# A change to a kernel

A Trainium2 kernel in Tile. Each change is traced through the code before it is run; then its result is given, and at the end why.

## The inputs

From the reference program:

~~~python
D_MODEL = 2048
BATCH = 1
SEQ = 256
DEPTH = 2
GRID_W = 64
CTX_LEN = 256
N_MIXERS = 2
N_RET_LAYERS = (DEPTH + 1) // 2
N_ATTN_LAYERS = DEPTH // 2
RET_HEADS = 8
RET_DK = D_MODEL // RET_HEADS
RET_DV = 2 * RET_DK
RET_CHUNK = 128
RET_QK_W = RET_HEADS * RET_DK
RET_V_W = RET_HEADS * RET_DV
RET_IN = 2 * RET_QK_W + 2 * RET_V_W
ATTN_HEADS = 16
ATTN_KV_HEADS = 4
ATTN_HEAD_DIM = D_MODEL // ATTN_HEADS
ATTN_GROUP = ATTN_HEADS // ATTN_KV_HEADS
WINDOW = 128
ATTN_BLOCK = 128
ATTN_Q_W = ATTN_HEADS * ATTN_HEAD_DIM
ATTN_KV_W = ATTN_KV_HEADS * ATTN_HEAD_DIM
ATTN_IN = 2 * ATTN_Q_W + 2 * ATTN_KV_W
ROPE_BASE = 10000.0
EPS = 1e-6
NEG_INF = -1e30
DEPTH_2 = 1
MEM_LEN = 256
HEAD_DIM = 128
MOBA_HEADS = 8
MOBA_BLOCK = 256
MOBA_TOPK = 3
MOBA_Q_CHUNK = 16
DIL_CONFIGS = ((128, 1), (512, 4), (2048, 16))
DIL_HEADS_PER_GROUP = 4
MEM_HEADS = 4
MEM_HEAD_DIM = 256
ROPE_THETA = 10000.0
RMS_EPS = 1e-6
NEG = -1e30
N_BRANCH = 3
W_A = MOBA_HEADS * HEAD_DIM
def setup_inputs(seed=0):
    out = dict(first_inputs(seed))
    for name, value in second_inputs(seed + 1).items():
        if name != "x":
            out[name + "_2"] = value
    return out
def setup_inputs(seed=0):
    import zlib
    import numpy as np
    out = dict(_drawn_inputs(seed))
    spreads = {}
    factors = {'ada_b': 5.337,
     'ret_norm_gain': 2.804,
     'attn_q_gain': 8.0,
     'attn_k_gain': 8.0,
     'attn_sink': 8.0,
     'norm_in_g_2': 6.421,
     'norm_mem_g_2': 8.0}
    for name, (base, spread) in spreads.items():
        noise = np.random.default_rng([zlib.crc32(name.encode()), seed]).standard_normal(out[name].shape)
        drawn = base * np.exp(spread * noise) if base else spread * noise
        out[name] = __import__('jax').numpy.asarray(drawn.astype(out[name].dtype))
    for name, factor in factors.items():
        out[name] = (out[name] * factor).astype(out[name].dtype)
    return out
~~~

## The kernel

This version passes the check below. Parts that the changes do not touch are left out, as marked.

~~~python
from collections import deque
from contextlib import ExitStack
import numpy as np
import concourse.bass as bass
import concourse.tile as tile
from concourse import mybir
from concourse._compat import with_exitstack
F16 = mybir.dt.float16
F32 = mybir.dt.float32
F32R = mybir.dt.float32r
AF = mybir.ActivationFunctionType
ALU = mybir.AluOpType
AX = mybir.AxisListType
P = 128
LOOK = 3
D = 2048
NT = 256
KT = D // P
EPS = 1e-6
NEG = -1e30
C_ID = 0
C_RROPE = 128
C_AROPE = C_RROPE + 1024
C_SROPE = C_AROPE + 512
C_MWIN = C_SROPE + 512
C_MCAUS = C_MWIN + 512
C_MDIL = C_MCAUS + 512
C_END = C_MDIL + 3 * 512
def _angles(n2, pos):
    inv = np.float32(10000.0) ** (-np.arange(n2, dtype=np.float32) / np.float32(n2))
    return pos.astype(np.float32)[:, None] * inv[None, :].astype(np.float32)
# ... lines 32 to 58 left out
    def mask(ok):
        return np.where(ok, f(0), f(NEG)).astype(f).reshape(P, -1)
# ... lines 61 to 71 left out
    def __init__(self, pieces):
        self.pieces = pieces
        self.raw = None
        self.left = 0
class Step:
    def __init__(self, unit, half, fn):
        self.unit, self.half, self.fn = unit, half, fn
        self.pre, self.post = [], []
        self.rate = 1
        self.w = None
@with_exitstack
def kernel_body(ctx: ExitStack, tc: tile.TileContext, A: dict, out: bass.AP, tap=None, stop=None):
    nc = tc.nc
    V, S, PE, G, SY = nc.vector, nc.scalar, nc.tensor, nc.gpsimd, nc.sync
    cp = ctx.enter_context(tc.tile_pool(name="cp", bufs=1))
    rg = ctx.enter_context(tc.tile_pool(name="rg", bufs=1))
    tp = ctx.enter_context(tc.tile_pool(name="tp", bufs=1))
    wp = ctx.enter_context(tc.tile_pool(name="wp", bufs=3))
    ps_g = ctx.enter_context(tc.tile_pool(name="ps_g", bufs=8, space=bass.MemoryType.PSUM))
    dp = ctx.enter_context(tc.tile_pool(name="dp", bufs=1, space=bass.MemoryType.DRAM))
    ctx.enter_context(tc.manual_schedule())
    cnt = [0]
    def nm(s):
        cnt[0] += 1
        return f"{s}_{cnt[0]}"
    def reg(i, shape, dt=F32):
        return rg.tile([P] + list(shape), dt, tag=f"c{i}", name=nm(f"c{i}"))
    def et(shape=(512,), dt=F32):
        return tp.tile([P] + list(shape), dt, tag="e", name=nm("e"), bufs=4)
    def bt(shape=(512,), dt=F32):
        return tp.tile([P] + list(shape), dt, tag="b", name=nm("b"), bufs=5)
    def rrt(shape, dt=F32):
        return tp.tile([P] + list(shape), dt, tag="rr", name=nm("rr"))
    def iot_(shape, dt=F32):
        return tp.tile([P] + list(shape), dt, tag="io", name=nm("io"))
    def st(shape):
        return tp.tile([P] + list(shape), F32, tag="s", name=nm("s"), bufs=12)
    def pg(shape=(512,)):
        return ps_g.tile([P] + list(shape), F32, tag="g", name=nm("g"))
    def pa(shape=(512,)):
        return ps_g.tile([P] + list(shape), F32, tag="g", name=nm("a"))
    def const(shape, name, dt=F32):
        return cp.tile([P] + list(shape), dt, tag=name, name=name)
    def f32(ap):
        return ap.bitcast(F32)
    def split(src, H, L):
        S.copy(H, src)
        V.tensor_sub(L, src, f32(H))
    def mm3(ps, a, b, start, stop):
        PE.matmul(ps, a[0], b[0], start=start, stop=False)
        PE.matmul(ps, a[0], b[1], start=False, stop=False)
        PE.matmul(ps, a[1], b[0], start=False, stop=stop)
    bgq = deque()
    steps = []
    def pump(n):
        while n and bgq:
            try:
                next(bgq[0])
                n -= 1
            except StopIteration:
                bgq.popleft()
    def drain():
        while bgq:
            pump(1)
    flags = set()
    def drain_until(flag):
        while flag not in flags:
            pump(1)
    def ada_unit(W, r0, c0, fn):
        steps.append(Step(Unit([(0, 512, W[r0 : r0 + 512, c0 : c0 + 512])]), None, fn))
    def gemm(W, units, cols, mode, prov, done, nt=2, interleave=None, each=None, narrow=False):
        box = {}
        mine = []
        nm_ = 4 if mode == "B" else nt
        nk = 4 * len(units)
        pack = 2 if mode == "B" and narrow else 1
        def make(hs, u, half):
            def fn(wH, wL):
                if hs == 0:
                    box["ps"] = []
                for m in range(nm_):
                    if hs == 0:
                        if pack == 1:
                            box["ps"].append(pg())
                        elif m % 2 == 0:
                            bank = pg([2, NT])
                            box["ps"] += [bank[:, 0], bank[:, 1]]
                    ps = box["ps"][m]
                    head, tail = m % pack == 0, m % pack == pack - 1
                    for q in range(2):
                        kt = 4 * u + 2 * half + q
                        first = hs == 0 and q == 0
                        last = hs * 2 + q == nk - 1
                        if mode == "B":
                            w = (wH[:, q, m * P : m * P + P], wL[:, q, m * P : m * P + P])
                            pieces = prov(kt)
                            for H, L, o, n in pieces:
                                mm3(ps[:, o : o + n], w, (H, L), first and head and o == 0, last and tail and o == pieces[-1][2])
                        else:
                            mm3(ps, prov(kt, m), (wH[:, q], wL[:, q]), first, last)
                if hs * 2 + 2 == nk:
                    done(box["ps"])
            return fn
        hs = 0
        for u in units:
            un = Unit([(o, n, W[u * 512 : u * 512 + 512, c0 : c0 + n]) for o, (c0, n) in _offs(cols)])
            for half in range(2):
                s = Step(un, half, make(hs, u, half))
                steps.append(s)
                mine.append(s)
                hs += 1
                if each:
                    each()
            if interleave:
                interleave()
        return mine
    def _offs(cols):
        o, r = 0, []
        for c0, n in cols:
            r.append((o, (c0, n)))
            o += n
        return r
# ... lines 194 to 197 left out
    def rows(t, r0, ap, n, eng=G):
        eng.dma_start(t[r0 : r0 + n, :], ap.rearrange("(r p) -> r p", p=P))
# ... lines 200 to 248 left out
    def gen_vectors():
        tv2 = pa([2, P])
        PE.transpose(tv2[:, 0, 0:98], v2[0:98, :], ident[0:98, 0:98])
        PE.transpose(tv2[:, 1, 0:80], v3[0:80, :], ident[0:80, 0:80])
        V.tensor_copy(vec2, tv2[:, 0, 0:98])
        V.tensor_copy(vec1[:, 16:96], tv2[:, 1, 0:80])
        yield
    def gen_decay():
        a0, a1, a2, a3 = et([16]), et([16]), et([16]), et([16])
        V.tensor_scalar(a0, lg, -1.0, None, op0=ALU.mult)
        V.tensor_tensor(a0, a0, lg, op=ALU.max)
        S.activation(a0, a0, AF.Exp, scale=-1.0)
        V.tensor_scalar(a1, a0, 2.0, None, op0=ALU.add)
        V.reciprocal(a1, a1)
        V.tensor_tensor(a0, a0, a1, op=ALU.mult)
        V.tensor_tensor(a1, a0, a0, op=ALU.mult)
        V.tensor_scalar(a2, a1, 1.0 / 15, 1.0 / 13, op0=ALU.mult, op1=ALU.add)
        for k in (11, 9, 7, 5, 3, 1):
            V.tensor_tensor(a2, a2, a1, op=ALU.mult)
            V.tensor_scalar(a2, a2, 1.0 / k, None, op0=ALU.add)
        V.tensor_tensor(a2, a2, a0, op=ALU.mult)
        V.tensor_scalar(a3, lg, 0.0, None, op0=ALU.min)
        V.scalar_tensor_tensor(lg, a2, -2.0, a3, op0=ALU.mult, op1=ALU.add)
        yield
    mods = [[const([KT, 2], f"mod{l}{j}") for j in range(3)] for l in range(2)]
    def ada_chunk(l, c, after=None):
        box = {}
        W = A["ada_w"][l]
# ... lines 277 to 315 left out
    mkD = dp.tile([8, P, NT], F32, name="mkD")
    mvD = dp.tile([2, P, 1024], F32, name="mvD")
    xD = dp.tile([4, P, 4, 512], F32, name="xD")
    yD = dp.tile([8, P, 4, 512], F32, name="yD")
    x1D = dp.tile([2, P, 8, NT], F32, name="x1D")
    mH = [reg(12, [8, NT], F32R), reg(13, [8, NT], F32R)]
    mL = [reg(14, [8, NT], F32R), reg(15, [8, NT], F32R)]
    def row_sums(tile_, q):
        for k in range(4):
            j = et()
            S.activation(j, tile_[:, k * 512 : k * 512 + 512], AF.Square, accum_out=q[:, k : k + 1])
    def row_rstd(r, q, n):
        t = st([n])
        V.tensor_reduce(t, q, axis=AX.X, op=ALU.add)
        S.activation(t, t, AF.Sqrt, scale=1.0 / D, bias=epsb)
        V.reciprocal(r, t)
# ... lines 332 to 347 left out
    def mem_T(f):
        ps = pa([NT])
        for t in range(2):
            PE.transpose(ps[:, t * P : t * P + P], nat[t][:, f * P : f * P + P], ident)
        H, L = mH[f // 8][:, f % 8], mL[f // 8][:, f % 8]
        S.activation(H, ps, AF.Copy, scale=memg[:, f : f + 1])
        V.scalar_tensor_tensor(L, ps, memg[:, f : f + 1], f32(H), op0=ALU.mult, op1=ALU.subtract)
    def gen_mem():
        q = const([2, 4], "mq")
        for t in range(2):
            row_sums(nat[t], q[:, t])
            yield
        row_rstd(rcm, q, 2)
        yield
        yield from spread_rows(rbm, rcm, 2)
        yield
# ... lines 364 to 387 left out
    def gen_h(j):
        xH[j] = reg(j, [4, 512], F32R)
        xL[j] = reg(4 + j, [4, 512], F32R)
        sh, sc, _ = mods[0]
        for k in range(4):
            kt = 4 * j + k
            t = et()
            V.tensor_tensor(t, xT[j][:, k], rb0, op=ALU.mult)
            for i in range(2):
                h = t[:, i * NT : i * NT + NT]
                V.tensor_scalar(h, h, sc[:, kt, i : i + 1], sh[:, kt, i : i + 1], op0=ALU.mult, op1=ALU.add)
            split(t, xH[j][:, k], xL[j][:, k])
            if k == 3:
                flags.add(f"h{j}")
            yield
    MK = {}
    def mem_k(c):
        def done(ps):
            if c == 0:
                MK["k"] = reg(4, [8, NT])
            for m in range(4):
                V.tensor_tensor(MK["k"][:, c * 4 + m], ps[m], rbm, op=ALU.mult)
            if c == 1:
                G.dma_start(mkD.rearrange("f p t -> p f t"), MK["k"])
        return dict(
            W=A["w_mem_kv_2"][0], cols=[(c * 512, 512)], mode="B",
            prov=lambda kt: [(mH[kt // 8][:, kt % 8], mL[kt // 8][:, kt % 8], 0, NT)], done=done, narrow=True,
        )
    def mem_v(c):
        def done(ps):
            e = reg(5 if c == 0 else 12, [2, 512])
            for m in range(2):
                S.activation(e[:, m], ps[m], AF.Copy, scale=rcm[:, m : m + 1])
            G.dma_start(mvD[:, :, c * 512 : c * 512 + 512].rearrange("m p c -> p m c"), e)
        return dict(
            W=A["w_mem_kv_2"][0], cols=[(1024 + c * 512, 512)], mode="A",
# ... lines 424 to 428 left out
        )
    rW = A["ret_w_in"][0]
    iot = iot_([4, 384], F16)
    G.dma_start(iot.rearrange("p a b -> p (a b)"), A["iota"])
    def load_rrope():
        R["rope"] = rrt([2, 2, NT])
        G.dma_start(R["rope"].rearrange("p a b c -> p (a b c)"), A["consts"][:, C_RROPE : C_RROPE + 1024])
    def xprov(kt):
        return [(xH[kt // 4][:, kt % 4], xL[kt // 4][:, kt % 4], 0, 512)]
    def xprovA(kt, m):
        return (
            xH[kt // 4][:, kt % 4, m * P : m * P + P],
            xL[kt // 4][:, kt % 4, m * P : m * P + P],
        )
    R = {}
    def ret_qk_done(h):
        def done(ps):
            qkH = R["qkH"] = reg(8, [4, 512], F32R)
            qkL = R["qkL"] = reg(9, [4, 512], F32R)
            for m in range(4):
                e = et([2, NT])
                sw, raw = e[:, 0], e[:, 1]
                S.copy(sw[0:64], ps[m][64:128, 0:NT])
                S.copy(sw[64:128], ps[m][0:64, 0:NT])
                V.tensor_tensor(raw, ps[m][:, 0:NT], R["rope"][:, 0, m % 2], op=ALU.mult)
                V.tensor_tensor(sw, sw, R["rope"][:, 1, m % 2], op=ALU.mult)
                V.tensor_tensor(raw, raw, sw, op=ALU.add)
                S.copy(qkH[:, m, NT:512], ps[m][:, NT:512])
                V.tensor_sub(qkL[:, m, NT:512], ps[m][:, NT:512], f32(qkH[:, m, NT:512]))
                split(raw, qkH[:, m, 0:NT], qkL[:, m, 0:NT])
            bgq.append(ret_S(h))
        return done
    def ret_v_done(h):
        def done(ps):
            R["vH"] = reg(10, [4, 512], F32R)
            R["vL"] = reg(11, [4, 512], F32R)
            for m in range(4):
                split(ps[m], R["vH"][:, m], R["vL"][:, m])
            bgq.append(ret_PV(h))
        return done
    def ret_g_done(h):
        def done(ps):
            sg = R["sg"] = reg(12, [4, 512])
            for m in range(4):
                S.activation(sg[:, m], ps[m], AF.Silu)
            bgq.append(ret_Y(h))
        return done
    def ret_S(h):
        qkH, qkL = R["qkH"], R["qkL"]
        E = bt([384])
        G1 = bt([384])
        G2 = bt([384])
        V.tensor_scalar(E, iot[:, 0], lg[:, h : h + 1], None, op0=ALU.mult)
        V.scalar_tensor_tensor(E, iot[:, 1], lg[:, 8 + h : 9 + h], E, op0=ALU.mult, op1=ALU.add)
        S.activation(E, E, AF.Exp)
        S.activation(G1, iot[:, 2], AF.Exp, scale=lg[:, h : h + 1])
        S.activation(G2, iot[:, 3], AF.Exp, scale=lg[:, 8 + h : 9 + h])
        V.tensor_tensor(G1, G1, G2, op=ALU.add)
        yield
        PH = R["PH"] = reg(14, [1536], F32R)
        PL = R["PL"] = reg(15, [1536], F32R)
        for t in range(2):
            u0 = P - P * t
            ps = pa()
            for d in range(2):
                k0 = NT + t * P
                mm3(
                    ps,
                    (qkH[:, 2 + d, k0 : k0 + P], qkL[:, 2 + d, k0 : k0 + P]),
                    (qkH[:, d], qkL[:, d]),
                    d == 0,
                    d == 1,
                )
            raw = bt()
            V.scalar_tensor_tensor(raw[:, 0:NT], ps[:, 0:NT], 0.0625, G1[:, u0 : u0 + NT], op0=ALU.mult, op1=ALU.mult)
            V.scalar_tensor_tensor(raw[:, NT:512], ps[:, NT:512], 0.0625, E[:, u0 : u0 + NT], op0=ALU.mult, op1=ALU.mult)
            split(raw, PH[:, t * 512 : t * 512 + 512], PL[:, t * 512 : t * 512 + 512])
            yield
        ps = pa([2, NT])
        for t in range(2):
            for d in range(2):
                mm3(
                    ps[:, t],
                    (qkH[:, 2 + d, t * P : t * P + P], qkL[:, 2 + d, t * P : t * P + P]),
                    (qkH[:, d, 0:NT], qkL[:, d, 0:NT]),
                    d == 0,
                    d == 1,
                )
        raw = bt()
        for t in range(2):
            u0 = P - P * t
            V.scalar_tensor_tensor(raw[:, t * NT : t * NT + NT], ps[:, t], 0.0625, E[:, u0 : u0 + NT], op0=ALU.mult, op1=ALU.mult)
        split(raw, PH[:, 1024:1536], PL[:, 1024:1536])
        yield
    def sum_bc(acc, n, w, r=None):
        aH, aL = bt([w], F32R), bt([w], F32R)
        split(acc, aH, aL)
        yield
        ps = pa([w])
        PE.matmul(ps, ones, aH, start=True, stop=False)
        PE.matmul(ps, ones, aL, start=False, stop=True)
        r = bt([w]) if r is None else r
        S.activation(r, ps, AF.Sqrt, scale=1.0 / n, bias=epsb)
        V.reciprocal(r, r)
        return r
    def ret_PV(h):
        vH, vL, PH, PL = R["vH"], R["vL"], R["PH"], R["PL"]
        o = R["o"] = reg(13, [4, 512])
        acc = None
        for j in range(4):
            ps = pa()
            for t in range(2):
                mm3(
                    ps,
                    (vH[:, 2 + t, j * P : j * P + P], vL[:, 2 + t, j * P : j * P + P]),
                    (PH[:, t * 512 : t * 512 + 512], PL[:, t * 512 : t * 512 + 512]),
                    t == 0,
                    False,
                )
            for t in range(2):
                c = 1024 + t * NT
                mm3(
                    ps[:, 0:NT],
                    (vH[:, t, j * P : j * P + P], vL[:, t, j * P : j * P + P]),
                    (PH[:, c : c + NT], PL[:, c : c + NT]),
                    False,
                    t == 1,
                )
            S.copy(o[:, j], ps)
            sq = bt()
            S.activation(sq, ps, AF.Square)
            if acc is None:
                acc = sq
            else:
                V.tensor_tensor(acc, acc, sq, op=ALU.add)
            yield
        R["r"] = yield from sum_bc(acc, 512, 512)
        yield
    def ret_Y(h):
        o, r, sg = R["o"], R["r"], R["sg"]
        for j in range(4):
            V.scalar_tensor_tensor(o[:, j], o[:, j], retg[:, h * 4 + j : h * 4 + j + 1], r, op0=ALU.mult, op1=ALU.mult)
            V.tensor_tensor(o[:, j], o[:, j], sg[:, j], op=ALU.mult)
            if j % 2:
                yield
        G.dma_start(yD[h], o)
        yield
    def at(step, fn):
        step.pre.append(fn)
    ada0 = [ada_chunk(0, c) for c in range(12)]
    ada1 = [ada_chunk(1, c) for c in range(12)]
    bgq.append(gen_vectors())
    bgq.append(gen_mem())
    def spread(queue):
        def f(n=1):
            for _ in range(n):
                if queue:
                    queue.popleft()()
        return f
    def queue_h(j):
        bgq.append(gen_h(j))
    def x_load(t):
        SY.dma_start(xn[t], A["x" if t < 2 else "ctx"][0, (t % 2) * P : (t % 2) * P + P, :])
    aq = deque(f for c in (4, 0, 5, 1, 6, 2, 7, 3) for f in ada0[c])
    sp = spread(aq)
    mine = []
    for kw in (mem_k(0), mem_k(1), mem_v(0), mem_v(1)):
        mine += gemm(units=range(4), interleave=sp, **kw)
    for t in range(4):
        at(mine[3 + 2 * t], lambda t=t: x_load(t))
    at(mine[15], lambda: bgq.append(gen_x()))
    at(mine[18], lambda: queue_h(0))
    steps[-1].post.append(lambda: queue_h(1))
    part = {}
    def part_out(name, region):
        def done(ps):
            t = part[name] = reg(region, [4, 512])
            for m in range(4):
                S.copy(t[:, m], ps[m])
        return done
    def part_in(name, done):
        def f(ps):
            for m in range(4):
                V.tensor_tensor(ps[m], ps[m], part[name][:, m], op=ALU.add)
            done(ps)
        return f
    def qk_cols(h):
        return [(h * 256, 256), (2048 + h * 256, 256)]
    def v_cols(h):
        return [(4096 + h * 512, 512)]
    def g_cols(h):
        return [(8192 + h * 512, 512)]
    sp(2)
    s2 = len(steps)
    w2_first = steps[s2 - 2].unit
    gemm(rW, range(0, 2), qk_cols(0), "B", xprov, part_out("qk", 13), each=lambda: sp(2))
    at(steps[s2], drain)
    steps[s2 + 8].post.append(lambda: queue_h(2))
    gemm(rW, range(0, 2), v_cols(0), "A", xprovA, part_out("v", 12), nt=4, each=lambda: sp(2))
    steps[-2].post.append(lambda: (queue_h(3), bgq.append(gen_decay())))
    s3 = len(steps)
    w2_last = steps[-1].unit
    gemm(rW, range(2, 4), qk_cols(0), "B", xprov, part_in("qk", ret_qk_done(0)))
    def spill_x():
        for j in range(4):
            G.dma_start(xD[j], xT[j])
    at(steps[s3], lambda: (drain_until("h2"), spill_x()))
    at(steps[s3 + 2], lambda: (drain_until("h3"), drain(), load_rrope()))
    gemm(rW, range(2, 4), v_cols(0), "A", xprovA, part_in("v", ret_v_done(0)), nt=4)
    adaq = deque(x for c in ada0[8:12] + ada1 for x in c)
    sp = spread(adaq)
    for h in range(8):
        if h:
            gemm(rW, range(4), qk_cols(h), "B", xprov, ret_qk_done(h), interleave=sp)
            gemm(rW, range(4), v_cols(h), "A", xprovA, ret_v_done(h), nt=4, interleave=sp)
        gemm(rW, range(4), g_cols(h), "B", xprov, ret_g_done(h), interleave=sp)
    oW = A["ret_w_out"][0]
    yH, yL = [None] * 4, [None] * 4
    X1 = {}
    ystage = deque()
    def yprov(kt):
        h = (kt // 4) % 4
        return [(yH[h][:, kt % 4], yL[h][:, kt % 4], 0, 512)]
    def y_load(kt):
        e = (rrt if (kt // 2) % 2 == 0 else iot_)([2, 512])
        G.dma_start(e, yD[kt // 4][:, kt % 4 : kt % 4 + 2])
        ystage.append(e)
    def y_split(kt):
        h, j = (kt // 4) % 4, kt % 4
        if j == 0:
            yH[h] = reg(h, [4, 512], F32R)
            yL[h] = reg(4 + h, [4, 512], F32R)
        split(ystage.popleft(), yH[h][:, j : j + 2], yL[h][:, j : j + 2])
    def y_prefetch(base, kt0):
        gem = [s for s in steps if s.half is not None]
        for i in range(8):
            kt = kt0 + 2 * i
            b = gem[gem.index(base) + i - 2]
            at(b, lambda kt=kt: y_split(kt))
            b = gem[gem.index(base) + i - 4]
            b.post.append(lambda kt=kt: y_load(kt))
    def x1_alloc():
        drain()
        X1["l"] = [reg(8, [8, NT]), reg(9, [8, NT])]
        X1["c"] = [reg(10, [8, NT]), reg(11, [8, NT])]
        for q in range(4):
            f0 = (q % 2) * 4
            G.dma_start(X1["l"][q // 2][:, f0 : f0 + 4], xD[q][:, :, 0:NT])
            G.dma_start(X1["c"][q // 2][:, f0 : f0 + 4], xD[q][:, :, NT:512])
    gt0 = mods[0][2]
    def out0_done(c, half):
        def done(ps):
            xs = {k: [X1[k][(c * 4 + m) // 8][:, (c * 4 + m) % 8] for m in range(4)] for k in "lc"}
            def add(i, k):
                for m in range(4):
                    f = c * 4 + m
                    V.scalar_tensor_tensor(
                        xs[k][m], ps[m][:, i * NT : i * NT + NT], gt0[:, f, i : i + 1], xs[k][m], op0=ALU.mult, op1=ALU.add
                    )
            def sums(i, k):
                if c == 0 and i == 0:
                    X1["acc"] = bt([2, NT])
                for m in range(4):
                    a = X1["acc"][:, i]
                    if c + m == 0:
                        S.activation(a, xs[k][m], AF.Square)
                    else:
                        sq = et([NT])
                        S.activation(sq, xs[k][m], AF.Square)
                        V.tensor_tensor(a, a, sq, op=ALU.add)
            add(0, "l")
            if half and c == 3:
                sqrt_table()
                sums(0, "l")
                g = h1_norm(0, "l")
                next(g)
                add(1, "c")
                for _ in g:
                    pass
                for kt in range(4):
                    h1_make(kt, 0, "l")
                sums(1, "c")
                for i in range(2):
                    G.dma_start(x1D[i], X1["l"][i])
                bgq.append(h1_norm(1, "c"))
            else:
                add(1, "c")
                if half:
                    sums(0, "l")
                    sums(1, "c")
        return done
    def sqrt_table():
        d_ = st([1])
        S.activation(d_, epsb, AF.Sqrt)
    for half in range(2):
        for c in range(4):
            mine = gemm(oW, range(4 * half, 4 * half + 4), [(c * 512, 512)], "B", yprov, out0_done(c, half), interleave=sp)
            if c == 0:
                y_prefetch(mine[0], 16 * half)
                if half == 0:
                    at(mine[6], x1_alloc)
    while adaq:
        adaq.popleft()()
    aW = A["attn_w_in"][0]
    h1 = {}
    SCALE = P ** -0.5
    def h1_norm(i, k):
        if i == 0:
            h1["r"] = bt([2, NT])
            h1["H"], h1["L"] = {}, {}
        o = 4 * i
        h1["H"][k] = [reg(o, [8, NT], F32R), reg(o + 1, [8, NT], F32R)]
        h1["L"][k] = [reg(o + 2, [8, NT], F32R), reg(o + 3, [8, NT], F32R)]
        yield from sum_bc(X1["acc"][:, i], D, NT, h1["r"][:, i])
        yield
    def h1_make(kt, i, k):
        sh, sc, _ = mods[1]
        h = et([NT])
        V.tensor_tensor(h, X1[k][kt // 8][:, kt % 8], h1["r"][:, i], op=ALU.mult)
        V.tensor_scalar(h, h, sc[:, kt, i : i + 1], sh[:, kt, i : i + 1], op0=ALU.mult, op1=ALU.add)
        split(h, h1["H"][k][kt // 8][:, kt % 8], h1["L"][k][kt // 8][:, kt % 8])
    def h1p(kt):
        return [
            (h1["H"][k][kt // 8][:, kt % 8], h1["L"][k][kt // 8][:, kt % 8], i * NT, NT) for i, k in enumerate("lc")
        ]
    def h1pl(kt):
        return h1p(kt)[:1]
    def h1pA(kt, m):
        k = "lc"[m // 2]
        s = slice((m % 2) * P, (m % 2) * P + P)
        return (h1["H"][k][kt // 8][:, kt % 8, s], h1["L"][k][kt // 8][:, kt % 8, s])
    T = {}
    def rope_sw(dst, src, w):
        for a in range(0, P, 2 * w):
            S.copy(dst[a : a + w], src[a + w : a + 2 * w])
            S.copy(dst[a + w : a + 2 * w], src[a : a + w])
    def at_k_done(ps):
        kr = T["kr"] = reg(9, [4, 512])
        for m in range(4):
            S.copy(kr[:, m], ps[m])
        bgq.append(at_k())
    def at_k():
        kr = T["kr"]
        kH = T["kH"] = reg(12, [4, 512], F32R)
        kL = T["kL"] = reg(13, [4, 512], F32R)
        for m in range(4):
# ... lines 775 to 778 left out
            yield
            e = et([2, NT])
            rope_sw(e[:, 0], kr[:, m, 0:NT], 32)
            k = kr[:, m, 0:NT]
            V.tensor_tensor(e[:, 0], e[:, 0], T["rope"][:, 1], op=ALU.mult)
            V.tensor_tensor(k, k, T["rope"][:, 0], op=ALU.mult)
            V.tensor_tensor(k, k, e[:, 0], op=ALU.add)
            split(kr[:, m], kH[:, m], kL[:, m])
            yield
    def at_v_done(ps):
        T["vH"] = reg(14, [4, 512], F32R)
        T["vL"] = reg(15, [4, 512], F32R)
        for m in range(4):
            split(ps[m], T["vH"][:, m], T["vL"][:, m])
        bgq.append(at_core(0))
    def at_q_done(g):
        def done(ps):
            drain()
            if g == 0:
                rm = rrt([2, 2, NT])
                T["rope"], T["mask"] = rm[:, 0], rm[:, 1]
                G.dma_start(T["rope"].rearrange("p a b -> p (a b)"), A["consts"][:, C_AROPE : C_AROPE + 512])
                G.dma_start(T["mask"].rearrange("p a b -> p (a b)"), A["consts"][:, C_MWIN : C_MWIN + 512])
            T["go"] = reg(8, [2, 4, NT])
            qr = T["qr"] = reg(10, [2, 4, NT])
            for m in range(4):
                S.activation(qr[:, 0, m], ps[m][:, 0:NT], AF.Copy, scale=qgain)
                S.activation(qr[:, 1, m], ps[m][:, 0:NT], AF.Square)
            if g:
                bgq.append(at_prep(g))
                bgq.append(at_core(g))
        return done
    def at_prep(g):
        qr = T["qr"]
        sq = reg(11, [2, 4, NT], F32R)
        for i in range(2):
            s = slice(2 * i, 2 * i + 2)
            split(qr[:, 1, s], sq[:, 0, s], sq[:, 1, s])
        yield
        yield
        ps = pa([NT])
        for h in range(4):
            for i in range(2):
                PE.matmul(ps[0:32], sel[:, 32 - h : 64 - h], sq[:, i, h], start=h + i == 0, stop=h + i == 4)
        e = et([NT])
        S.copy(e[0:32], ps[0:32])
        sw = [et([2, NT]), et([2, NT])]
        for i in range(2):
            s = slice(2 * i, 2 * i + 2)
            rope_sw(sw[i], qr[:, 0, s], 32)
        yield
        ps = pa([2, 32])
        for t in range(2):
            PE.transpose(ps[:, t], e[0:32, t * P : t * P + P], ident[0:32, 0:32])
        rq = st([2, 4])
        S.activation(rq, ps[:, :, 0:4], AF.Sqrt, scale=1.0 / P, bias=epsb)
        V.reciprocal(rq, rq)
        V.tensor_scalar(rq, rq, SCALE, None, op0=ALU.mult)
        yield
        qHL = reg(11, [2, 4, NT], F32R)
        for h in range(4):
            w = sw[h // 2][:, h % 2]
            q = qr[:, 0, h]
            G.tensor_tensor(w, w, T["rope"][:, 1], op=ALU.mult)
            G.tensor_tensor(q, q, T["rope"][:, 0], op=ALU.mult)
            G.tensor_tensor(q, q, w, op=ALU.add)
            if h % 2:
                s = slice(h - 1, h + 1)
                split(qr[:, 0, s], qHL[:, 0, s], qHL[:, 1, s])
        yield
        T["q"], T["rq"] = qHL, rq
        yield
# ... lines 851 to 864 left out
    def attend(nh, qf, kf, vf, nk, nd, scale, mask, sink, of, ptreg, d=2):
# ... lines 866 to 872 left out
        def scores(h):
# ... lines 874 to 901 left out
            if sink is not None:
                V.tensor_scalar(nmx, mx, sinkb[:, sink(h) : sink(h) + 1], -1.0, op0=ALU.max, op1=ALU.mult)
            else:
                V.tensor_scalar(nmx, mx, -1.0, None, op0=ALU.mult)
            sm[h], mxs[h] = s, nmx
        def softmax(h):
            s, nmx = sm[h], mxs.pop(h)
            sm_, rc = st([2]), st([2])
            for i in range(2):
                S.activation(s[i], s[i], AF.Exp, bias=nmx[:, i : i + 1], accum_out=sm_[:, i : i + 1])
            if sink is not None:
                es = st([2])
                S.activation(es, nmx, AF.Exp, bias=sinkb[:, sink(h) : sink(h) + 1])
                V.tensor_tensor(sm_, sm_, es, op=ALU.add)
            V.reciprocal(rc, sm_)
            for i in range(2):
                V.tensor_scalar(s[i], s[i], rc[:, i : i + 1], None, op0=ALU.mult)
        def transposes(h):
            s = sm.pop(h)
            t = pt2[h % 2]
            for k0 in range(0, nkt, 2):
                ps = pa([2, NT])
                for kk in range(2):
                    for i in range(2):
                        PE.transpose(ps[:, kk, i * P : i * P + P], s[i][:, (k0 + kk) * P : (k0 + kk) * P + P], ident)
                split(ps, t[:, 0, k0 : k0 + 2], t[:, 1, k0 : k0 + 2])
            pts[h] = t
        def values(h):
            t = pts.pop(h)
            ps = pa([2, NT])
            for j in range(nd):
                for k in range(nkt):
                    v = vf(h, k) if nd == 1 else vf(h, k, j)
                    mm3(ps[:, j], v, (t[:, 0, k], t[:, 1, k]), k == 0, k == nkt - 1)
            for j in range(nd):
                S.copy(of(h, j), ps[:, j])
# ... lines 938 to 948 left out
    def at_g_done(g):
        def done(ps):
            for m in range(4):
                S.activation(T["go"][:, 0, m], ps[m][:, 0:NT], AF.Silu)
            bgq.append(at_y(g))
        return done
    def at_y(g):
        if g == 0:
            Y1["H"] = [reg(4, [8, NT], F32R), reg(5, [8, NT], F32R)]
            Y1["L"] = [reg(6, [8, NT], F32R), reg(7, [8, NT], F32R)]
        o = T["go"][:, 1]
        for i in range(2):
            s = slice(2 * i, 2 * i + 2)
            V.tensor_tensor(o[:, s], o[:, s], T["go"][:, 0, s], op=ALU.mult)
            f = g * 4 + 2 * i
            split(o[:, s], Y1["H"][f // 8][:, f % 8 : f % 8 + 2], Y1["L"][f // 8][:, f % 8 : f % 8 + 2])
            yield
    def at_g(g):
        gemm(aW, range(4), [(3072 + g * 512, 512)], "B", h1pl, at_g_done(g), narrow=True)
    def at_q(g):
        return gemm(aW, range(4), [(g * 512, 512)], "B", h1pl, at_q_done(g), narrow=True)
    mine = at_q(0)
    mine += gemm(aW, range(4), [(2048, 512)], "B", h1p, at_k_done)
    for i in range(6):
        for q in range(2):
            at(mine[i], lambda kt=4 + 2 * i + q: h1_make(kt, 0, "l"))
    at(mine[3], drain)
    for i in range(8):
        for q in range(2):
            at(mine[3 + i], lambda kt=2 * i + q: h1_make(kt, 1, "c"))
    mine[10].post.append(lambda: bgq.append(at_prep(0)))
    gemm(aW, range(4), [(2560, 512)], "A", h1pA, at_v_done, nt=4)
    at_g(0)
    for g in range(1, 4):
        at_q(g)
        at_g(g)
    X2 = {}
    def y1p(kt):
        return [(Y1["H"][kt // 8][:, kt % 8], Y1["L"][kt // 8][:, kt % 8], 0, NT)]
    gt1 = mods[1][2]
    def out1_done(c):
        def done(ps):
            if c == 0:
                drain()
                X2["T"] = [reg(12, [8, NT]), reg(13, [8, NT])]
                for i in range(2):
                    G.dma_start(X2["T"][i], x1D[i])
                X2["H"] = [reg(0, [8, NT], F32R), reg(1, [8, NT], F32R)]
                X2["L"] = [reg(2, [8, NT], F32R), reg(3, [8, NT], F32R)]
            for m in range(4):
                f = c * 4 + m
                x = X2["T"][f // 8][:, f % 8]
                V.scalar_tensor_tensor(x, ps[m][:, 0:NT], gt1[:, f, 0:1], x, op0=ALU.mult, op1=ALU.add)
                H, L = X2["H"][f // 8][:, f % 8], X2["L"][f // 8][:, f % 8]
                S.activation(H, x, AF.Copy, scale=ing[:, f : f + 1])
                V.scalar_tensor_tensor(L, x, ing[:, f : f + 1], f32(H), op0=ALU.mult, op1=ALU.subtract)
            for m in range(4):
                f = c * 4 + m
                x = X2["T"][f // 8][:, f % 8]
                sq = et([NT]) if f else bt([NT])
                S.activation(sq, x, AF.Square)
                if f == 0:
                    X2["acc"] = sq
                else:
                    V.tensor_tensor(X2["acc"], X2["acc"], sq, op=ALU.add)
            if c == 3:
                bgq.append(x2_norm())
        return done
    def x2_norm():
        rb = X2["rb"] = cp.tile([P, NT], F32, tag="cT", name="rb2")
# ... lines 1019 to 1039 left out
        V.tensor_reduce(r, q, axis=AX.X, op=ALU.add)
# ... lines 1041 to 1045 left out
    for c in range(4):
        mine = gemm(pW, range(4), [(c * 512, 512)], "B", y1p, out1_done(c), narrow=True)
        if c == 0:
            at(mine[6], drain)
    bW = A["w_in_2"][0]
    def h2p(kt):
        return [(X2["H"][kt // 8][:, kt % 8], X2["L"][kt // 8][:, kt % 8], 0, NT)]
    def h2pA(kt, m):
        s = slice(m * P, m * P + P)
        return (X2["H"][kt // 8][:, kt % 8, s], X2["L"][kt // 8][:, kt % 8, s])
    B = {}
    def rope_done(name, region):
        def done(ps):
            if name == "q":
                drain()
            t = B[name] = reg(region, [2, 4, NT], F32R)
            bgq.appendleft(rope_evac(ps, t))
        return done
# ... lines 1064 to 1077 left out
    def v2_done(name, region, then=None):
        def done(ps):
            t = B[name] = reg(region, [2, 2, 512], F32R)
            for m in range(2):
                H, L = t[:, 0, m], t[:, 1, m]
                rc = X2["rc"][:, m : m + 1]
                S.activation(H, ps[m], AF.Copy, scale=rc)
                V.scalar_tensor_tensor(L, ps[m], rc, f32(H), op0=ALU.mult, op1=ALU.subtract)
            if then:
                then()
        return done
    def gate_done(func, name, then=None):
        def done(ps):
            if func == AF.Sigmoid:
                drain()
            t = B[name] = iot_([4, NT])
            for m in range(4):
                V.tensor_tensor(t[:, m], ps[m][:, 0:NT], X2["rb"], op=ALU.mult)
            for m in range(0, 4, 2):
                S.activation(t[:, m : m + 2], t[:, m : m + 2], func)
            if then:
                then()
        return done
    def load_mask(o):
        m = B["mask"] = X2["mask"]
        G.dma_start(m.rearrange("p a b -> p (a b)"), A["consts"][:, o : o + 512])
    def gen_mul_y(z, oname, H, L):
        o = B[oname]
        for i in range(2):
            s = slice(2 * i, 2 * i + 2)
            V.tensor_tensor(o[:, s], o[:, s], B[z][:, s], op=ALU.mult)
            split(o[:, s], H(s), L(s))
            yield
    DS, DV = [None] * 3, [None] * 3
    def dil_scores(g):
        q, k = B["q"], B["k"]
        load_mask(C_MDIL + g * 512)
        s = DS[g] = reg(6 + g, [4, 2, NT])
        for h in range(4):
            ps = pa([2, NT])
            for i in range(2):
                mm3(ps[:, i], (q[:, 0, h, i * P : i * P + P], q[:, 1, h, i * P : i * P + P]), (k[:, 0, h], k[:, 1, h]), True, True)
            V.scalar_tensor_tensor(s[:, h], ps, SCALE, B["mask"], op0=ALU.mult, op1=ALU.add)
            yield
    def dil_core():
# ... lines 1123 to 1141 left out
        def transposes(h):
            PH, PL = pts[h] = reg(9, [6, NT], F32R), reg(12, [6, NT], F32R)
            for g in range(3):
                ps = pa([2, NT])
                for k in range(2):
                    for i in range(2):
                        PE.transpose(ps[:, k, i * P : i * P + P], DS[g][:, h, i, k * P : k * P + P], ident)
                split(ps, PH[:, 2 * g : 2 * g + 2], PL[:, 2 * g : 2 * g + 2])
        def values(h):
            PH, PL = pts.pop(h)
# ... lines 1152 to 1171 left out
    def dil_fin():
        yb = B["yb"] = reg(10, [2, 4, NT], F32R)
        yield from gen_mul_y("zb", "do", lambda s: yb[:, 0, s], lambda s: yb[:, 1, s])
# ... lines 1175 to 1178 left out
        def setv(g=g):
            DV[g] = B[f"v{g}"]
# ... lines 1181 to 1183 left out
    def qm_done(c):
        def done(ps):
            drain()
            t = B["q"] = reg(11, [2, 4, NT], F32R)
            for m in range(4):
                e = et([NT])
                V.tensor_tensor(e, ps[m][:, 0:NT], X2["rb"], op=ALU.mult)
                split(e, t[:, 0, m], t[:, 1, m])
            bgq.append(mem_core(c))
        return done
# ... lines 1194 to 1219 left out
    def mem_fin(c):
        if c == 0:
            B["ymH"], B["ymL"] = reg(8, [8, NT], F32R), reg(9, [8, NT], F32R)
        yield from gen_mul_y(
            "z", "o",
            lambda s: B["ymH"][:, 4 * c + s.start : 4 * c + s.stop],
            lambda s: B["ymL"][:, 4 * c + s.start : 4 * c + s.stop],
        )
# ... lines 1228 to 1246 left out
    def moba_fin(c):
        if c == 0:
            B["yaH"], B["yaL"] = reg(6, [8, NT], F32R), reg(7, [8, NT], F32R)
        yield from gen_mul_y(
            "z", "o",
            lambda s: B["yaH"][:, 4 * c + s.start : 4 * c + s.stop],
            lambda s: B["yaL"][:, 4 * c + s.start : 4 * c + s.stop],
        )
    for c in range(2):
        gemm(bW, range(4), [(c * 512, 512)], "B", h2p, rope_done("q", 11), narrow=True)
        gemm(bW, range(4), [(1024 + c * 512, 512)], "B", h2p, rope_done("k", 12), narrow=True)
        gemm(bW, range(4), [(2048 + c * 512, 512)], "A", h2pA, v2_done("v", 13, lambda c=c: bgq.append(moba_core(c))))
        gemm(bW, range(4), [(3072 + c * 512, 512)], "B", h2p, gate_done(AF.Silu, "z", lambda c=c: bgq.append(moba_fin(c))), narrow=True)
    M = {}
    def yap(kt):
        return [(B["yaH"][:, kt], B["yaL"][:, kt], 0, NT)]
    def ybp(kt):
        return [(B["yb"][:, 0, kt], B["yb"][:, 1, kt], 0, NT)]
    def ymp(kt):
        return [(B["ymH"][:, kt], B["ymL"][:, kt], 0, NT)]
    def proj_done(c, i):
        def done(ps):
            g = B["gate"]
            if i == 0:
                M["acc"] = reg(11, [4, NT])
            acc = M["acc"]
            if i == 2 and c == 0:
                M["H"] = [reg(12, [8, NT], F32R), reg(13, [8, NT], F32R)]
                M["L"] = [reg(14, [8, NT], F32R), reg(15, [8, NT], F32R)]
            for m in range(4):
                if i == 0:
                    V.tensor_tensor(acc[:, m], ps[m][:, 0:NT], g[:, m], op=ALU.mult)
                else:
                    V.tensor_tensor(g[:, m], ps[m][:, 0:NT], g[:, m], op=ALU.mult)
                    V.tensor_tensor(acc[:, m], acc[:, m], g[:, m], op=ALU.add)
                if i == 2:
                    f = c * 4 + m
                    split(acc[:, m], M["H"][f // 8][:, f % 8], M["L"][f // 8][:, f % 8])
        return done
    for c in range(4):
        for i, (o, W, n, pr) in enumerate(
            ((15360, A["w_proj_m_2"][0], 2, ymp), (13312, A["w_proj_b_2"][0], 1, ybp), (11264, A["w_proj_a_2"][0], 2, yap))
        ):
            gemm(bW, range(4), [(o + c * 512, 512)], "B", h2p, gate_done(AF.Sigmoid, "gate"), narrow=True)
            gemm(W, range(n), [(c * 512, 512)], "B", pr, proj_done(c, i), narrow=True)
            if c == 0 and i == 0:
                steps[-2 * n].pre.append(lambda: drain())
    fW = A["w_out_2"][0]
    def mp(kt, m):
        s = slice(m * P, m * P + P)
        return (M["H"][kt // 8][:, kt % 8, s], M["L"][kt // 8][:, kt % 8, s])
    def fin_done(c):
        def done(ps):
            if c == 0:
                M["g"] = reg(0, [4, 512])
                G.dma_start(M["g"].rearrange("p a b -> p (a b)"), A["norm_final_g_2"].unsqueeze(0).to_broadcast([P, D]))
                M["q"] = const([2, 4], "fq")
            for m in range(2):
                x = X2["n"][m][:, c]
                V.tensor_tensor(x, ps[m], x, op=ALU.add)
                j = et()
                S.activation(j, x, AF.Square, accum_out=M["q"][:, m, c : c + 1])
                V.tensor_tensor(x, x, M["g"][:, c], op=ALU.mult)
            if c == 3:
                r, r2 = st([2]), st([2])
                V.tensor_reduce(r, M["q"], axis=AX.X, op=ALU.add)
                S.activation(r, r, AF.Sqrt, scale=1.0 / D, bias=epsb)
                V.reciprocal(r2, r)
                for m in range(2):
                    for k in range(4):
                        x = X2["n"][m][:, k]
                        if k % 2:
                            S.activation(x, x, AF.Copy, scale=r2[:, m : m + 1])
                        else:
                            V.tensor_scalar(x, x, r2[:, m : m + 1], None, op0=ALU.mult)
                        SY.dma_start(out[0, m * P : m * P + P, k * 512 : k * 512 + 512], x)
        return done
    for c in range(4):
        gemm(fW, range(4), [(c * 512, 512)], "A", mp, fin_done(c))
    units = []
    for s in steps:
        if not units or units[-1] is not s.unit:
            units.append(s.unit)
        s.unit.left += 1
    slots = dict.fromkeys((0, 1, 2, "c0", "c1", "c10", "c11", "c14", "c15"))
    w2 = (units.index(w2_first), units.index(w2_last))
    spare = {"c0": (8, 20), "c1": (8, 30), "c10": (0, 13), "c11": (0, 13), "c14": w2, "c15": w2}
    loaded = [0]
    def usable(k, n):
        o = slots[k]
        return (o is None or o.left == 0) and (isinstance(k, int) or spare[k][0] <= n <= spare[k][1])
    def load():
        while loaded[0] < len(units):
            u = units[loaded[0]]
            free = [k for k in slots if usable(k, loaded[0])]
            if not free:
                return
            k = free[0]
            slots[k] = u
            if isinstance(k, int):
                u.raw = wp.tile([P, 4, 512], F32, tag=f"raw{k}", name=nm("raw"), bufs=1)
            else:
                u.raw = reg(int(k[1:]), [4, 512])
            for o, n_, ap in u.pieces:
                SY.dma_start(u.raw[:, :, o : o + n_], ap.rearrange("(k p) c -> p k c", p=P))
            loaded[0] += 1
    for i, s in enumerate(steps):
        s.i = i
    products = [s for s in steps if s.half is not None]
    state = [0, 0]
    def split_to(n, last):
        while state[0] < min(n, len(products)):
# ... lines 1359 to 1365 left out
            H = wp.tile([P, 2, 512], F32R, tag="wH", name=nm("wH"))
            L = wp.tile([P, 2, 512], F32R, tag="wL", name=nm("wL"))
            split(s.unit.raw[:, 2 * s.half : 2 * s.half + 2], H, L)
            s.w = (H, L)
            s.unit.left -= 1
# ... lines 1371 to 1375 left out
    for f in range(4, 16):
        mem_T(f)
    for i, s in enumerate(steps):
        if stop is not None and i >= stop:
            break
# ... lines 1381 to 1387 left out
        if s.half is None:
            s.fn(s.unit.raw)
            s.unit.left -= 1
        else:
            s.fn(*s.w)
        load()
        for f in s.post:
            f()
        pump(s.rate)
# ... lines 1397 to 1399 left out
_INS = [
# ... lines 1401 to 1405 left out
_OUTS = [((1, 256, 2048), 'float32')]
def kernel(**inputs):
# ... lines 1408 to 1414 left out
    def add(name, a):
        arrays[f"in_{name}_dram"] = a
        args[name] = nc.dram_tensor(f"in_{name}_dram", a.shape, _mybir.dt.from_np(a.dtype), kind="ExternalInput").ap()
# ... lines 1418 to 1423 left out
    out = nc.dram_tensor("out_0_dram", shape, _mybir.dt.from_np(_np.dtype(dtype)), kind="ExternalOutput").ap()
# ... lines 1425 to 1429 left out
~~~

## The check

Each version is built for the chip and then run in the instruction-level simulator with its race detector on. The run must end, and the outputs must be finite and agree with the reference within bounds. A version can fail by a data race, a semaphore race, a deadlock, NaN or inf, wrong values, a read of memory that it has not written, or a refusal by the build. The simulator fills memory that was never written with NaN and refuses most reads of bytes that still belong to an earlier tile. Tile gives a tile its slot at its first write; tiles of one tag take their slots in the order in which the code first writes them, while other ready work may be reordered; a deadlock over slots is found when the kernel is built. The race detector takes semaphore waits and drains, with what follows from them, as order. Queue order serves between TensorE's matmuls and transposes, except in the row-tile case below; on another engine it does not order a compute instruction's write after an earlier compute instruction's read, whatever the distance. It also counts as data races, when nothing orders them, two engines on one PSUM bank and 32-partition quadrant, reads included; two matmuls from different row tiles of one tiling mode into one bank and quadrant; and two Pool instructions in which different Q7 cores both read or both write the same 16 partitions, the cores being counted from each operand's start partition. A wait on an engine's compute instruction covers its earlier compute instructions. Most reads of SBUF or PSUM bytes last written under another tensor's name are refused, padding included.

## Change 1, to the kernel above

~~~diff
--- before.py
+++ after.py
@@ -457,6 +457,9 @@
                 V.tensor_sub(qkL[:, m, NT:512], ps[m][:, NT:512], f32(qkH[:, m, NT:512]))
                 split(raw, qkH[:, m, 0:NT], qkL[:, m, 0:NT])
             bgq.append(ret_S(h))
+            if h == 0:
+                bgq.append(ret_PV(h))
+                bgq.append(ret_Y(h))
         return done
     def ret_v_done(h):
         def done(ps):
@@ -464,14 +467,16 @@
             R["vL"] = reg(11, [4, 512], F32R)
             for m in range(4):
                 split(ps[m], R["vH"][:, m], R["vL"][:, m])
-            bgq.append(ret_PV(h))
+            if h:
+                bgq.append(ret_PV(h))
         return done
     def ret_g_done(h):
         def done(ps):
             sg = R["sg"] = reg(12, [4, 512])
             for m in range(4):
                 S.activation(sg[:, m], ps[m], AF.Silu)
-            bgq.append(ret_Y(h))
+            if h:
+                bgq.append(ret_Y(h))
         return done
     def ret_S(h):
         qkH, qkL = R["qkH"], R["qkL"]
@@ -621,27 +626,32 @@
     sp(2)
     s2 = len(steps)
     w2_first = steps[s2 - 2].unit
-    gemm(rW, range(0, 2), qk_cols(0), "B", xprov, part_out("qk", 13), each=lambda: sp(2))
+    counts = iter((2, 1, 1, 1, 2, 1, 1, 1, 2, 1, 1, 0))
+    each = lambda: sp(next(counts))
+    gemm(rW, range(0, 2), v_cols(0), "A", xprovA, part_out("v", 12), nt=4, each=each)
     at(steps[s2], drain)
-    steps[s2 + 8].post.append(lambda: queue_h(2))
-    gemm(rW, range(0, 2), v_cols(0), "A", xprovA, part_out("v", 12), nt=4, each=lambda: sp(2))
+    gemm(rW, range(0, 2), g_cols(0), "B", xprov, part_out("g", 14), each=each)
+    gemm(rW, range(0, 2), qk_cols(0), "B", xprov, part_out("qk", 13), each=each)
+    steps[s2 + 10].post.append(lambda: queue_h(2))
     steps[-2].post.append(lambda: (queue_h(3), bgq.append(gen_decay())))
     s3 = len(steps)
     w2_last = steps[-1].unit
-    gemm(rW, range(2, 4), qk_cols(0), "B", xprov, part_in("qk", ret_qk_done(0)))
     def spill_x():
         for j in range(4):
             G.dma_start(xD[j], xT[j])
+    gemm(rW, range(2, 4), v_cols(0), "A", xprovA, part_in("v", ret_v_done(0)), nt=4)
     at(steps[s3], lambda: (drain_until("h2"), spill_x()))
     at(steps[s3 + 2], lambda: (drain_until("h3"), drain(), load_rrope()))
-    gemm(rW, range(2, 4), v_cols(0), "A", xprovA, part_in("v", ret_v_done(0)), nt=4)
     adaq = deque(x for c in ada0[8:12] + ada1 for x in c)
     sp = spread(adaq)
     for h in range(8):
         if h:
             gemm(rW, range(4), qk_cols(h), "B", xprov, ret_qk_done(h), interleave=sp)
             gemm(rW, range(4), v_cols(h), "A", xprovA, ret_v_done(h), nt=4, interleave=sp)
-        gemm(rW, range(4), g_cols(h), "B", xprov, ret_g_done(h), interleave=sp)
+            gemm(rW, range(4), g_cols(h), "B", xprov, ret_g_done(h), interleave=sp)
+        else:
+            gemm(rW, range(2, 4), g_cols(0), "B", xprov, part_in("g", ret_g_done(0)), interleave=sp)
+            gemm(rW, range(2, 4), qk_cols(0), "B", xprov, part_in("qk", ret_qk_done(0)), interleave=sp)
     oW = A["ret_w_out"][0]
     yH, yL = [None] * 4, [None] * 4
     X1 = {}
@@ -705,7 +715,7 @@
                 add(1, "c")
                 for _ in g:
                     pass
-                for kt in range(4):
+                for kt in (0, 2):
                     h1_make(kt, 0, "l")
                 sums(1, "c")
                 for i in range(2):
@@ -743,10 +753,12 @@
         yield
     def h1_make(kt, i, k):
         sh, sc, _ = mods[1]
-        h = et([NT])
-        V.tensor_tensor(h, X1[k][kt // 8][:, kt % 8], h1["r"][:, i], op=ALU.mult)
-        V.tensor_scalar(h, h, sc[:, kt, i : i + 1], sh[:, kt, i : i + 1], op0=ALU.mult, op1=ALU.add)
-        split(h, h1["H"][k][kt // 8][:, kt % 8], h1["L"][k][kt // 8][:, kt % 8])
+        j = kt % 8
+        h = et([2, NT])
+        V.tensor_tensor(h, X1[k][kt // 8][:, j : j + 2], h1["r"][:, i : i + 1].to_broadcast([P, 2, NT]), op=ALU.mult)
+        for q in range(2):
+            V.tensor_scalar(h[:, q], h[:, q], sc[:, kt + q, i : i + 1], sh[:, kt + q, i : i + 1], op0=ALU.mult, op1=ALU.add)
+        split(h, h1["H"][k][kt // 8][:, j : j + 2], h1["L"][k][kt // 8][:, j : j + 2])
     def h1p(kt):
         return [
             (h1["H"][k][kt // 8][:, kt % 8], h1["L"][k][kt // 8][:, kt % 8], i * NT, NT) for i, k in enumerate("lc")
@@ -970,12 +982,10 @@
     mine = at_q(0)
     mine += gemm(aW, range(4), [(2048, 512)], "B", h1p, at_k_done)
     for i in range(6):
-        for q in range(2):
-            at(mine[i], lambda kt=4 + 2 * i + q: h1_make(kt, 0, "l"))
+        at(mine[i], lambda kt=4 + 2 * i: h1_make(kt, 0, "l"))
     at(mine[3], drain)
     for i in range(8):
-        for q in range(2):
-            at(mine[3 + i], lambda kt=2 * i + q: h1_make(kt, 1, "c"))
+        at(mine[3 + i], lambda kt=2 * i: h1_make(kt, 1, "c"))
     mine[10].post.append(lambda: bgq.append(at_prep(0)))
     gemm(aW, range(4), [(2560, 512)], "A", h1pA, at_v_done, nt=4)
     at_g(0)
@@ -1328,9 +1338,9 @@
         if not units or units[-1] is not s.unit:
             units.append(s.unit)
         s.unit.left += 1
-    slots = dict.fromkeys((0, 1, 2, "c0", "c1", "c10", "c11", "c14", "c15"))
+    slots = dict.fromkeys((0, 1, 2, "c0", "c1", "c10", "c11", "c15"))
     w2 = (units.index(w2_first), units.index(w2_last))
-    spare = {"c0": (8, 20), "c1": (8, 30), "c10": (0, 13), "c11": (0, 13), "c14": w2, "c15": w2}
+    spare = {"c0": (8, 20), "c1": (8, 30), "c10": (0, 13), "c11": (0, 13), "c15": w2}
     loaded = [0]
     def usable(k, n):
         o = slots[k]
~~~

### Trace

1. Hunks in the diff's order.
- `ret_qk_done`: for h=0 it now queues `ret_S`, `ret_PV` and `ret_Y` together. `ret_v_done` and `ret_g_done` queue only `if h`.
- Head-0 first halves: order v, g, qk instead of qk, v. The ada steps come from `counts`, a new `part_out("g", 14)` takes tag c14, and the `queue_h(2)` post moves from s2+8 to s2+10.
- Head-0 second halves: v, then g (`part_in`), then qk.
- `h1_make`: handles two kt at once, with `et([2, NT])` and a broadcast of `h1["r"]`. Its callers step by 2.
- `slots`/`spare`: c14 is dropped.

2. Does `counts` fit? Each half calls `each`; three gemms of two units give 12 calls, and the tuple has 12 entries, so `next` does not run out. The sum is 14. If a chunk has four units (its body is partly left out; 2048 rows in blocks of 512 suggest it), `aq` holds 32: 16 go in the mem phase, 2 in `sp(2)`, 14 here, total 32. The old code gave 7 useful calls of 2, also 14. `sp` is rebound only later, after these calls have run at construction.

3. Is `queue_h(2)` placed after its modulation values? Steps from s2: P, A19, A20, P, A21, P, A22, P, A23, P, A24, A25. So s2+10 is A24. The queue order 4,0,5,1,6,2 puts chunks 6 and 2 complete at 24; the old s2+8 was also A24 (P A A P A A P A A). The last steps are P11, A32, P12 because the last count is 0, so `steps[-2]` is A32, as before. `queue_h(3)` is therefore right.

4. Do the second halves see h2 and h3? s3 to s3+3 are now v, units 2 and 3. s3 reads kt 8 and 9, preceded by `drain_until("h2")`; s3+2 reads kt 12, preceded by `drain_until("h3"), drain()`. Later g and qk need nothing new. The rope load at s3+2 precedes its first use in `ret_qk_done(0)`, now later still.

5. Does moving v first overwrite live x data? `ret_v_done(0)` writes c10 and c11 at s3+3. The home of `xT` is in left-out lines, but every printed reader is traced earlier: `spill_x` at s3, and `gen_h(3)` drained at s3+2. With `bufs=1`, as in pool `rg`, a reused tag's writer waits for the earlier tile's accessors, so these bytes are ordered.

6. Tag c14. Its tiles in written order: `mL[0]`, read by mem matmuls that all precede s2; `part["g"]`, written at the end of the g first half and read by `part_in("g")`; then `PH` in `ret_S(0)`, queued only at `ret_qk_done(0)`, which follows the g second half. The raw-weight use of c14 would have collided with this, and it is removed by the slots hunk. c12: `part["v"]` is read at s3+3, and `sg` is written afterwards in `ret_g_done(0)`. c13: `part["qk"]` is read before `o` is allocated in `ret_PV(0)`. Each name is written before its reader.

7. Tag c15 still carries raw weights for indices from `w2_first` to `w2_last`. `steps[s2 - 2].unit` is still the first of the two `sp(2)` units. `w2_last` is now qk's second unit; it is split in full by step s3-1, and `PL = reg(15...)` comes several steps later. Interleaving ada between halves lists a unit twice in `units`, so it is loaded twice. The second load replaces `u.raw` with the same data, and a slot is reused only when `left == 0`. One slot fewer does not starve a step: loads go in order, and at a unit's step all earlier units are finished, so their slots are free. The lookahead inside `split_to` is left out.

8. Does background work finish in time for head 1? Yields: `ret_S` 4, `ret_PV` 4+1+1=6, `ret_Y` 3, total 13. With rate 1, the step of `ret_qk_done(0)` pumps one, the ada step after it another. Head 1's qk gemm has 7 halves and 3 ada steps before its done: 10. That is 12 pumps, so at most `ret_Y(0)` is left when `ret_qk_done(1)` rewrites c8 and c9. `ret_S(0)` was through earlier. Then c10/c11 (`ret_v_done(1)`), c12, c13 and c14 are rewritten only later. Even the unpumped `ret_Y(0)` reads c13, whose next tile comes in `ret_PV(1)`, queued behind it. Rates set in left-out lines could only be checked there.

9. The generators read `R` at first pump: `ret_PV(0)` takes `vH` long before `ret_v_done(1)`; `ret_Y(0)` takes `sg` before `ret_g_done(1)`. So both get head 0's tiles. The order of `bt` tiles (S, PV, Y per head) is unchanged.

10. PSUM: an ada chunk can stay open across gemms. For A21 to A24 the later allocations include the four g banks: 4 of v, 1 ada, then 4 of g after v's evacuation. In the head-0 second halves the adaq chunk opens in g and closes after qk, with four qk banks between; the eight slots carry this even in rotation. The four adaq calls for head 0 (2 units of g, 2 of qk) equal the old four.
`part_in("g")` is VectorE with one PSUM input and an fp32 PSUM output, which the Trainium skill's PSUM page permits. The following Silu reads that tile on ScalarE, an ordinary tracked dependence.

11. `h1_make` coverage. l: kt pairs 0 and 2 in `out0_done`, then 4+2i for i=0..5, i.e. 4 to 15. Made before `mine[i]`, used at `mine[i+2]`. c: 2i for i=0..7, made at `mine[3+i]`, used at `mine[8+i]`. At `mine[3]` the pre order is l make, `drain`, c make, so `h1["H"]["c"]` exists. j is even, so j+2 ≤ 8.

12. `h1_make` operands. `h1["r"][:, i : i + 1]` is [P,1,NT], broadcast by `to_broadcast([P, 2, NT])` with a zero step on a free dim; the partition dim is untouched. Both SBUF inputs start at partition 0, so the quadrant hazard on the VectorE page does not arise. Output and X1 slice are [P,2,NT]. The scalars index `kt + q`, matching the half `h[:, q]`, and the F32R targets are `j : j + 2`. `et([2, NT])` is 2 KiB, the size of the default `et`. For i=1 only row 1 of r, written by `sum_bc` before the drain ends, is read. Values agree with the old pairwise form.

13. Weighing: no fault was met. The riskiest new access is c14 as `part["g"]` between `mL[0]` and `PH`; it is closed by dropping "c14" from `slots` and by queueing `ret_S(0)` only in the last gemm's done. Remaining uncertainty lies in left-out rates, the lookahead and the builder's broadcast. The forecast is that the version passes.

Verdict before the run: it passes the check (chance of passing: 85 in 100).

### Result

The version passed the check.

## Why change 1 passed

A near version read memory that it had not written, or went out of bounds:

~~~text
RuntimeError: Attempt to read data for sbuf tensor mod00_125 (id: 26) accessed memory that's uninitialized
~~~

From that version to this one:

~~~diff
--- before.py
+++ after.py
@@ -631,7 +631,7 @@
     gemm(rW, range(0, 2), v_cols(0), "A", xprovA, part_out("v", 12), nt=4, each=each)
     at(steps[s2], drain)
-    steps[s2 + 8].post.append(lambda: queue_h(2))
     gemm(rW, range(0, 2), g_cols(0), "B", xprov, part_out("g", 14), each=each)
     gemm(rW, range(0, 2), qk_cols(0), "B", xprov, part_out("qk", 13), each=each)
+    steps[s2 + 10].post.append(lambda: queue_h(2))
     steps[-2].post.append(lambda: (queue_h(3), bgq.append(gen_decay())))
     s3 = len(steps)
~~~

The easiest place to break was the start of `gen_h(2)`, which reads `sh` and `sc` at kt 8 to 11. The shift values come from chunk 2, apparently the sixth in `(4, 0, 5, 1, 6, 2, 7, 3)`. With four steps per chunk, as the count of 32 fits, chunk 2 ends at the 24th ada step.

Sixteen ada steps run in the mem phase and two in `sp(2)`, so the first after s2 is the 19th. The tuple 2, 1, 1, 1, 2 then puts the 23rd at s2+8, the product at s2+9 and the 24th at s2+10. `steps[s2 + 10].post.append(lambda: queue_h(2))` starts the generator after that step.

The near version used `steps[s2 + 8]`. `post` runs just before `pump(s.rate)`, and `drain` at s2 had emptied the queue, so `gen_h(2)` read the shift before chunk 2 was complete. The message names `mod00_125`, which is `mods[0][0]`, the `sh` tile.

The deciding rule is the code's: reads are traced where the generator is pumped, and Tile orders no read after a write traced later. In the kernel before the change each of the first seven calls made two ada steps, so s2+8 was the 24th.

The trace in hindsight. Step 3 decided it: its list of steps gives A24 at s2+10, and recounting agrees. The tuple sums to 14 over 12 calls, and `steps[-2]` is the 32nd ada step. Step 7's "all earlier units are finished" is not shown: at an ada step between two halves, the enclosing unit still has a half to come, and whether it is already split lies in the left-out part of `split_to`. Steps 2 and 3 assume four ada steps per chunk, step 5 leaves the home of `xT` unseen, step 8 assumes rate 1, and step 10 assumes how an ada chunk holds its bank. The pass settles these doubts only for this build and the simulator; the chip is not run.

To carry over. When a change alters how many side steps fall between products, recount every hook placed by step index, such as `steps[s2 + 8]`, against the step that writes what the hooked generator reads.
